# A change to a kernel

A Trainium2 kernel in Tile. Each change is traced through the code before it is run; then its result is given, and at the end why.

## The inputs

From the reference program:

~~~python
D_MODEL = 1024
BATCH = 1
SEQ = 512
DEPTH = 2
HEAD_DIM = 64
CONV_CH = D_MODEL // 4
CONV_WIDTH = 31
ATT_WIDTH = 3 * D_MODEL // 8
N_ATT_HEADS = ATT_WIDTH // HEAD_DIM
DILATION_PAIRS = ((128, 1), (512, 4), (2048, 16))
ATT_BLOCK = 128
ALIBI_MAX_EXP = 8.0
MASK_VALUE = -1e30
REC_WIDTH = 3 * D_MODEL // 8
REC_KEY_DIM = 64
REC_VAL_DIM = 64
N_REC_HEADS = REC_WIDTH // REC_VAL_DIM
REC_KEY_WIDTH = N_REC_HEADS * REC_KEY_DIM
REC_CHUNK = 64
F_TINY = 1e-30
MIX_WIDTH = CONV_CH + ATT_WIDTH + REC_WIDTH
IN_SPLITS = (CONV_CH, CONV_CH, ATT_WIDTH, ATT_WIDTH, ATT_WIDTH,
             REC_KEY_WIDTH, REC_KEY_WIDTH, REC_KEY_WIDTH, REC_WIDTH, REC_WIDTH)
IN_COLS = sum(IN_SPLITS)
D_FF = ((8 * D_MODEL // 3 + 127) // 128) * 128
FFN_CONV_WIDTH = 3
N_MOD = 6
EPS = 1e-6
CHUNK = 64
Q_BLOCK = 128
ATT_HEADS = 8
ATT_HEAD_DIM = 64
IDX_HEADS = 8
IDX_DIM = 64
TOPK_MAX = 256
ROPE_THETA = 500000.0
ROPE_FRACTION_DIV = 4
GLA_HEADS = 4
GLA_DK = 128
GLA_DV = 256
GLA_TAU = 16.0
def setup_inputs(seed=0):
    out = dict(first_inputs(seed))
    for name, value in second_inputs(seed + 1).items():
        if name != "x":
            out[name + "_2"] = value
    return out
def setup_inputs(seed=0):
    import zlib
    import numpy as np
    out = dict(_drawn_inputs(seed))
    spreads = {}
    factors = {'norm1_w': 3.302,
     'conv_a_b': 8.0,
     'ln_a_w': 6.109,
     'ln_a_b': 8.0,
     'lb_gamma': 4.219,
     'rec_norm_w': 5.41,
     'gla_w_gate_2': 2.768,
     'gla_b_gate_2': 6.17,
     'gla_norm_g_2': 8.0,
     'b_mix_out_2': 2.726,
     'conv_b_2': 5.939,
     'norm2_w': 2.877}
    for name, (base, spread) in spreads.items():
        noise = np.random.default_rng([zlib.crc32(name.encode()), seed]).standard_normal(out[name].shape)
        drawn = base * np.exp(spread * noise) if base else spread * noise
        out[name] = __import__('jax').numpy.asarray(drawn.astype(out[name].dtype))
    for name, factor in factors.items():
        out[name] = (out[name] * factor).astype(out[name].dtype)
    return out
~~~

## The kernel

This version passes the check below. Parts that the changes do not touch are left out, as marked.

~~~python
import itertools
import math
from contextlib import ExitStack, contextmanager
import numpy as np
import concourse.bass as bass
import concourse.tile as tile
from concourse import mybir
F32 = mybir.dt.float32
F32R = mybir.dt.float32r
I32 = mybir.dt.int32
U8 = mybir.dt.uint8
AF = mybir.ActivationFunctionType
OP = mybir.AluOpType
PSUM = bass.MemoryType.PSUM
D = 1024
S = 512
# ... lines 17 to 19 left out
FF = 2816
NF = FF // 128
ALPHA = 4.0 ** 0.25
SLOPES = [float(np.float32(2.0 ** (-8.0 * i / 6))) for i in range(1, 7)]
OPEN = (4, 7, 8, 0, 2, 1, 3, 16)
FILL = (100, 115)
HEADS = 93
LAG = 2
# ... lines 28 to 34 stand in the diff
IQ, GQ, AQ, AK, GR, GB, GA = 1, 5, 9, 13, 17, 25, 33
FIRST_UP = (0, NF, 1)
MIX2 = (40, 16, 8, 40, 38, 40, 96)
BANKS = {"p": 4, "s": 2, "t": 1, "o": 1}
LNEXP = "natural_log_exp_and_others"
HALF = (slice(0, 256), slice(256, 512))
FULL = slice(0, 512)
def _cols(v):
    v = np.asarray(v)
    return np.ascontiguousarray(v.reshape(-1, 128).T)
def _pack_cm(w):
    K, C = w.shape
# ... lines 47 to 50 left out
VEC1 = (("b_ada", 48), ("norm1_w", 8), ("norm2_w", 8), ("conv_a_w", 62), ("conv_a_b", 2),
# ... lines 52 to 64 left out
def _constants():
# ... lines 66 to 75 left out
    c["sib"] = m
# ... lines 77 to 79 left out
    mult = (ad <= 64) * 1 + ((ad % 4 == 0) & (ad <= 256)) * 1 + ((ad % 16 == 0) & (ad <= 1024)) * 1
    t = np.zeros((6, 128, 896), np.float32)
    for h in range(6):
        with np.errstate(divide="ignore"):
            t[h] = np.where(mult > 0, -SLOPES[h] * ad + np.log(np.maximum(mult, 1)), NEG)
# ... lines 85 to 90 left out
def host_inputs(inp):
# ... lines 92 to 107 left out
    a["w1cm"] = np.stack([_pack_cm(cm[l]) for l in range(2)])
    a["w1open"] = a["w1cm"][0, OPEN, :, :].transpose(2, 1, 0, 3)
# ... lines 110 to 157 left out
    a.update(_constants())
# ... lines 159 to 173 left out
def part(g, n):
    yield from itertools.islice(g, n)
# ... lines 176 to 178 left out
def delay(g, n, cost):
    for _ in range(n):
        yield cost
    return (yield from g)
# ... lines 183 to 191 left out
def late(g, n, f):
    yield from itertools.islice(g, n)
    f()
    return (yield from g)
class Net:
    def __init__(self, tc, I, out, es):
        self.tc, self.nc, self.I, self.out = tc, tc.nc, I, out
        self.n = 0
        self.other = self.pinned = self.unpin = None
# ... lines 201 to 207 stand in the diff
        self.wp = pool("wts")
        self.hp = pool("hid")
        self.ps = pool("psum", space=PSUM)
        self.xd = es.enter_context(tc.tile_pool(name="xd", bufs=1, space=bass.MemoryType.DRAM))
        self.ident = self.one(self.cp, [128, 128], "ident")
        self.bones = self.one(self.cp, [128, 128], "bones")
        self.ones = self.one(self.cp, [128, 128], "ones")
        nc.vector.memset(self.ones, 1.0)
    def tile(self, pool, shape, tag, bufs, dt=F32):
        self.n += 1
        return pool.tile(shape, dt, name=f"{tag}_{self.n}", tag=tag, bufs=bufs)
    def one(self, pool, shape, name, dt=F32):
        return pool.tile(shape, dt, name=name, tag=name, bufs=1)
# ... lines 221 to 229 left out
    def bank(self, tag="p", shape=None):
        return self.tile(self.ps, shape or [128, S], tag, BANKS[tag])
    def load_x(self, src):
        self.xp = self.tc.alloc_tile_pool(name="x", bufs=1, side="right", reuse_waits="tile")
# ... lines 234 to 238 left out
    def store_x(self):
        self.n += 1
        d = self.xd.tile([128, NT, S], F32, name=f"xd{self.n}", tag="xd", bufs=1)
# ... lines 242 to 244 left out
    def split(self, H, L, src, eng=None):
        self.nc.scalar.copy(H, src)
        (eng or self.nc.vector).tensor_sub(L, src, H.bitcast(F32))
    def weights(self, src, pool=None):
        n, m = src.shape[1:]
        step = 512 // m
        out = []
        for i in range(0, n, step):
            c = min(step, n - i)
            raw = self.tile(self.wp, [128, step, m], "wraw", 4)
            self.nc.sync.dma_start(raw[:, :c], src[:, i:i + c])
            H = self.tile(pool or self.wp, [128, step, m], "wH", 4 if pool else 6, F32R)
            L = self.tile(pool or self.wp, [128, step, m], "wL", 4 if pool else 6, F32R)
# ... lines 258 to 266 left out
    def dense(self, src, xs, order=None):
        return drain(self.dense_steps(src, xs, order))
    def dense_tm(self, src, xs):
        return drain(self.dense_tm_steps(src, xs))
    def dense_steps(self, src, xs, order=None):
        order = order or range(len(xs))
        p = self.bank()
        K = len(xs)
        for k0 in range(0, K, 8):
            k1 = min(K, k0 + 8)
            w = self.weights(src[:, k0:k1])
            for i in range(k0, k1):
                k = order[i]
                self.mm3(p, w[k - k0], xs[k], i == 0, i == K - 1)
                self.tick()
                yield 0.65
        return p
    def tm_step(self, p, t, k, w, xs):
        x = xs[k]
        tk = slice(t * 128, t * 128 + 128)
        ins = self.mm3(p[t // 2][:, t % 2], (x[0][:, tk], x[1][:, tk]), w, k == 0 and t % 2 == 0, k == 7,
                       skip_group_check=True)
        if k == 0:
            if t % 2:
                self.after(ins, self.opened)
            self.opened = ins
    def dense_tm_steps(self, src, xs):
        p = [self.bank(shape=[128, 2, 256]) for _ in range(2)]
# ... lines 295 to 302 left out
    def turn(self, P, srcs, xs, order, norm, starts={}):
        K = len(xs)
        order = order or range(K)
# ... lines 306 to 309 left out
        for a, sl in enumerate(HALF):
            for i, (ct, w) in enumerate(zip(srcs, last)):
                p = self.bank(TURN[a][i], [128, 256])
                for n, k in enumerate(order):
                    self.mm3(p, w[k], (xs[k][0][:, sl], xs[k][1][:, sl]), n == 0, n == K - 1)
                    if a == 1 and i == 0 and n == 6:
                        norm.begin(0)
                        norm.emit(0, range(3))
                norm.take(ct, p, sl)
        norm.emit(0, range(3, 8))
        ps = [self.bank() for _ in starts]
        for a, sl in enumerate(HALF):
            for k in range(8):
                if a == 0 and k == TURN_AT:
                    norm.begin(1)
                    norm.emit(1, range(8))
                if starts:
                    x = norm.hs[k]
# ... lines 328 to 330 left out
    def after(self, ins, first):
        self.tc.add_manual_dep(getattr(ins, "ins", ins), getattr(first, "ins", first).name,
                               mybir.DependencyInfo(mybir.DependencyClass.NoSync, mybir.DependencyReason.DATA),
                               reason="bank opened")
    def behind(self, ins):
        if self.gate is not None:
            self.after(ins, self.gate)
# ... lines 338 to 346 left out
    def table(self, ins):
        self.other = ins
    def lnexp(self):
        self.pinned = self.nc.scalar.preload_act_table_set(LNEXP)
        if self.other is not None:
            self.after(self.pinned, self.other)
    def sigmoid(self, out, src, **kw):
        ins = self.nc.scalar.activation(out, src, AF.Sigmoid, **kw)
        if self.unpin is not None:
            self.after(ins, self.unpin)
            self.unpin = None
        self.table(ins)
    def act(self, out, src, func, **kw):
        ins = self.nc.scalar.activation(out, src, func, **kw)
        if self.pinned is not None:
            self.after(ins, self.pinned)
        self.unpin = ins
    def rsqrt(self, pool, tag, bufs, p, eps, scale, shape=None):
        r = self.tile(pool, shape or list(p.shape), tag, bufs)
        self.act(r, p, AF.Ln, bias=self.epst(eps)[:p.shape[0]], scale=scale)
# ... lines 367 to 374 stand in the diff
        N, nc = self.N, self.N.nc
        self.update(k, p, sl)
        if k == 0:
            nc.scalar.square(self.acc[:, sl], N.x[k][:, sl])
        else:
            q = N.tile(self.P, [128, S], "y", 4)
            nc.scalar.square(q[:, sl], N.x[k][:, sl])
# ... lines 382 to 387 stand in the diff
    def emit(self, a, ks):
        N, nc, sl = self.N, self.N.nc, HALF[a]
        for k in ks:
            if a == 0:
                self.hs.append(N.hidden())
            H, L = (t[:, sl] for t in self.hs[k])
            x, w = N.x[k][:, sl], self.w[:, k:k + 1]
            if self.sh is None:
                nc.vector.scalar_tensor_tensor(x, x, w, self.r, op0=OP.mult, op1=OP.mult)
                N.split(H, L, x)
            else:
                sh = self.sh[:, k:k + 1]
                t = N.tile(self.P, [128, S], "y", 4)[:, :256]
                nc.vector.scalar_tensor_tensor(t, x, w, self.r, op0=OP.mult, op1=OP.mult)
                nc.scalar.activation(H, t, AF.Identity, bias=sh)
                nc.vector.scalar_tensor_tensor(L, t, sh, H.bitcast(F32), op0=OP.add, op1=OP.subtract)
def silu_c(N, P, pool):
    nc = N.nc
    c = N.one(pool, [128, D], "c")
    row = N.one(P, [1, D], "crow")
    s = N.one(P, [1, D], "csig")
    nc.sync.dma_start(row, N.I["c"])
    N.sigmoid(s, row)
    nc.vector.tensor_mul(row, row, s)
    for i in range(2):
        p = N.bank("o")
# ... lines 414 to 420 stand in the diff
        w = N.tile(pool, [128, D], "ada", bufs)
        nc.sync.dma_start(w, N.I["w_ada"][l, j])
# ... lines 423 to 429 stand in the diff
    o = OFF1[name][0]
    w = N.one(N.cp, [128, 8], f"gw{which}")
    nc.vector.scalar_tensor_tensor(w, mod[:, sc:sc + 8], 1.0, vec[:, o:o + 8], op0=OP.add, op1=OP.mult)
    return w, mod[:, sh:sh + 8]
def conv_pad(N, P, pv, pg):
    nc = N.nc
    g = N.tile(P, [128, S], "tmp", N.ntmp)
    N.sigmoid(g, pg)
    pad = N.tile(P, [128, S + 30], "pad", 2)
    nc.gpsimd.memset(pad[:, :15], 0.0)
    nc.gpsimd.memset(pad[:, S + 15:], 0.0)
    nc.vector.tensor_mul(pad[:, 15:S + 15], pv, g)
    return pad
# ... lines 443 to 456 stand in the diff
    p = N.bank("s")
    for i in range(2):
        nc.tensor.matmul(p, N.ones, ys[i], start=i == 0, stop=i == 1)
    sq = []
    for i in range(2):
        nc.vector.scalar_tensor_tensor(ys[i], p, -1.0 / 256, ys[i], op0=OP.mult, op1=OP.add)
        q = N.tile(P, [128, S], "tmp", N.ntmp)
        nc.scalar.square(q, ys[i])
        sq.append(q)
    yield 2
    p = N.bank("s")
    for i in range(2):
        nc.tensor.matmul(p, N.ones, sq[i], start=i == 0, stop=i == 1)
    r = N.rsqrt(P, "tmp", N.ntmp, p, EPS, 1.0 / 256)
    w0, b0 = OFF1["ln_a_w"][0], OFF1["ln_a_b"][0]
    for i in range(2):
        nc.vector.tensor_mul(ys[i], ys[i], r)
        nc.vector.tensor_scalar(ys[i], ys[i], vec[:, w0 + i:w0 + i + 1], vec[:, b0 + i:b0 + i + 1],
                                op0=OP.mult, op1=OP.add)
def conv_silu(N, P, ys):
    for i in range(2):
        g = N.tile(P, [128, S], "tmp", N.ntmp)
        N.sigmoid(g, ys[i])
        N.nc.vector.tensor_mul(ys[i], ys[i], g)
def values(N, P, ps, vt, g):
    v = N.tile(P, [128, 4, 256], "V", N.nv)
    for t in range(4):
        N.nc.scalar.copy(v[:, t], ps[t])
    vt[g] = v
def head_values(N, P, vt, h):
# ... lines 487 to 490 left out
    nc.scalar.copy(v[:, :, :64], src)
    nc.gpsimd.tensor_sub(v[:, :, 64:], src, v[:, :, :64].bitcast(F32))
    return v
def weighted_values(N, P, v, SH, SL, dst, n=4):
    nc = N.nc
    o = N.bank("o", [128, 256])
# ... lines 497 to 500 left out
    nc.scalar.copy(lo, o[64:128])
# ... lines 502 to 506 left out
class Recurrence:
    def __init__(self, N, P, vec, l, sib):
        self.N, self.P, self.vec = N, P, vec
        self.sib = sib
        nc = N.nc
        o = OFF1["lb_gamma"][0]
        g0, g1 = vec[:, o:o + 6], vec[:, o + 6:o + 12]
        self.lb = self.oml = None
        if l == 1:
            lb = N.one(P, [128, 6], "lb")
            oml = N.one(P, [128, 6], "oml")
            m = N.one(P, [128, 6], "lbm")
            e0 = N.one(P, [128, 6], "lbe0")
            nc.vector.tensor_max(m, g0, g1)
            nc.vector.tensor_sub(e0, g0, m)
            nc.vector.tensor_sub(lb, g1, m)
            N.act(e0, e0, AF.Exp)
            N.act(lb, lb, AF.Exp)
            nc.vector.tensor_add(e0, e0, lb)
            nc.vector.reciprocal(e0, e0)
            nc.vector.tensor_mul(lb, lb, e0)
            nc.vector.tensor_scalar(oml, lb, -1.0, 1.0, op0=OP.mult, op1=OP.add)
            self.lb, self.oml = lb, oml
        self.q, self.fk, self.done = {}, {}, set()
    def queries(self, p, j):
        N, P, nc = self.N, self.P, self.N.nc
# ... lines 533 to 537 left out
    def gates(self, p, j, i):
        N, P, nc = self.N, self.P, self.N.nc
        if i == 0:
            self.fk[j] = N.tile(P, [128, 2, S], "rF", 2), N.tile(P, [128, 2, S], "rK", 2)
        F, K = self.fk[j]
        f, k = F[:, i], K[:, 1 - i]
        N.sigmoid(f, p)
        N.sigmoid(k, p, scale=-1.0)
        if self.lb is not None:
            c = slice(2 * j + i, 2 * j + i + 1)
            nc.vector.tensor_scalar(f, f, self.oml[:, c], self.lb[:, c], op0=OP.mult, op1=OP.add)
            nc.vector.tensor_scalar(k, k, self.oml[:, c], None, op0=OP.mult)
        if i == 1:
            nc.vector.tensor_scalar(F, F, 1e-30, None, op0=OP.max)
            self.done.add(j)
    def products(self, K, Q, blocks):
        N = self.N
        ps, at = [N.bank("s") for _ in range(2)], 0
        for ks, qs in blocks:
            w = qs.stop - qs.start
            for p, r in zip(ps, (slice(0, 64), slice(64, 128))):
# ... lines 559 to 561 left out
    def start(self, j):
        N, P, nc = self.N, self.P, self.N.nc
        q, (F, K) = self.q.pop(j), self.fk.pop(j)
        s = N.tile(P, [128, S], "tmp", N.ntmp)
        nc.vector.tensor_add(s, K[:, 0], K[:, 1])
        Q = N.tile(P, [128, 2, S], "rW", 2)
        nc.vector.tensor_mul(Q, F, q[:, None, :].to_broadcast([128, 2, S]))
        T = [F]
# ... lines 570 to 574 left out
        blk = [slice(128 * i, 128 * i + 128) for i in range(4)]
        ps = self.products(s, q, [(b, b) for b in blk])
        acc = N.tile(P, [128, 2, 4, 128], "rW", 2)
        for e in range(2):
            nc.scalar.copy(acc[:, e], ps[e].rearrange("p (b t) -> p b t", b=4))
        return Q, K, T, acc
    def operands(self, n, Q, K):
        N, m = self.N, S // (2 * n)
        view = lambda t, d: pattern(t, 0, (d, 2), (2 * n, m), (1, n))
        out = []
        for t in (K, Q):
            x = N.tile(self.P, [128, S], "rS", 5)
            N.nc.scalar.copy(view(x, n), view(t, S + n))
# ... lines 588 to 594 left out
    def level(self, lev, Q, K, T, acc):
        nc, n = self.N.nc, LEVELS[lev]
        f, b = slice(0, 64), slice(64, 128)
        ops = self.operands(n, Q, K)
        self.grow(n, Q, K, T[lev])
        yield 1
        blk = [slice(128 * i, 128 * i + 128) for i in range(4)]
        ps = self.products(*ops, [(x, x) for x in blk])
# ... lines 603 to 609 stand in the diff
    def cross(self, Q, K, T, acc):
        N, P = self.N, self.P
        blk = [slice(128 * i, 128 * i + 128) for i in range(4)]
        ops = self.operands(128, Q, K)
        self.grow(128, Q, K, T[7])
        yield None
        cr = self.products(*ops, [(blk[i], blk[i ^ 1]) for i in range(4)])
        ops = self.operands(256, Q, K)
        W = []
        def near(h):
            W.append([weight_tiles(N, P) for _ in range(2)])
            for e, (SH, SL) in enumerate(W[h]):
                for c in range(2):
                    i = 2 * h + c
                    N.split(SH[:, i, blk[c]], SL[:, i, blk[c]], acc[:, e, i])
                    N.split(SH[:, i, blk[1 - c]], SL[:, i, blk[1 - c]], cr[e][:, blk[i]])
        near(0)
        for h in range(2):
# ... lines 628 to 630 left out
            far = self.products(*ops, [(blk[k0 + i], slice(256 * h, 256 * h + 256)) for i in range(2)])
# ... lines 632 to 634 left out
    def pair(self, j, vt, o):
        N, P = self.N, self.P
        yield from ready_when(lambda: j in self.done, 1)
        x = self.start(j)
        yield 1
        for lev in range(len(LEVELS)):
            yield from self.level(lev, *x)
            yield 1
        yield from ready_when(lambda: j // 2 in vt, 1)
        v = [head_values(N, P, vt, 2 * j + e) for e in range(2)]
        a = 0
        for W in self.cross(*x):
            yield 1
            if W is None:
# ... lines 649 to 653 left out
    def finish(self, o, pg, mixed):
        N, P, nc = self.N, self.P, self.N.nc
# ... lines 656 to 658 left out
        p = N.bank("s")
        nc.tensor.matmul(p, N.bones, sq, start=True, stop=True)
# ... lines 661 to 664 left out
def q_part(N, P, q, odd, scale):
    nc = N.nc
    r = slice(64, 128) if odd else slice(0, 64)
    o = slice(0, 64) if odd else slice(64, 128)
    qs = N.tile(P, [128, S], *N.qtag, F32R)
    N.behind(nc.scalar.activation(qs[r], q[r], AF.Copy, scale=scale))
    nc.vector.scalar_tensor_tensor(qs[o], q[r], scale, qs[r].bitcast(F32), op0=OP.mult, op1=OP.subtract)
    return qs, r
def low_keys(N, P):
    N.kz = [N.one(P, [128, S], f"kz{e}", F32R) for e in range(2)]
    for e, t in enumerate(N.kz):
        N.nc.gpsimd.memset(t[64 - 64 * e:128 - 64 * e].bitcast(F32), 0.0)
def qk_parts(N, P, q, k, odd, scale):
    nc = N.nc
    qs, r = q_part(N, P, q, odd, scale)
    o = slice(0, 64) if odd else slice(64, 128)
    ks = N.tile(P, [128, S], *N.ktag, F32R)
    N.behind(nc.scalar.copy(ks[r], k[r]))
    N.behind(nc.scalar.copy(ks[o], k[r]))
# ... lines 684 to 686 left out
def softmax_rows(N, P, p, bias, w):
# ... lines 688 to 690 left out
    nc.vector.tensor_tensor_reduce(s, p[:, :w], bias, -1.0, 3e38, op0=OP.add, op1=OP.min, accum_out=st[:, 0:1])
    N.act(s, s, AF.Exp, scale=-1.0, bias=st[:, 0:1], accum_out=st[:, 1:2])
    nc.vector.reciprocal(st[:, 2:3], st[:, 1:2])
    nc.vector.tensor_scalar(s, s, st[:, 2:3], None, op0=OP.mult)
    return s
def transpose_probs(N, s, nk, qt, SH, SL):
    nc = N.nc
    p = N.bank("t", [128, 4, 128])
    for kt in range(nk):
        nc.tensor.transpose(p[:, kt], s[:, 128 * kt:128 * kt + 128], N.ident)
    o = slice(128 * (qt % 2), 128 * (qt % 2) + 128)
    N.split(SH[:, :nk, o], SL[:, :nk, o], p[:, :nk])
def attention_head(N, P, q, k, vt, h, out, bias, e, causal):
# ... lines 704 to 707 left out
    for a in range(2):
# ... lines 709 to 713 left out
        for t in (2 * a, 2 * a + 1):
            tk = slice(128 * t, 128 * t + 128)
            n = t + 1 if causal else 4
            w, wm = 128 * n, max(256, 128 * n)
            p = N.bank("s")
            nc.tensor.matmul(p[:, :wm], qh[:, tk], kh[:, :wm], start=True, stop=False)
            nc.tensor.matmul(p[:, :wm], qh[:, tk], kl[:, :wm], start=False, stop=True)
            s = softmax_rows(N, P, p, bias(t), w)
# ... lines 722 to 731 left out
def opening(N, P, c, mod, vec):
    nc, I = N.nc, N.I
    acc = N.tile(P, [128, S], "acc", 1)
    nc.scalar.square(acc, N.x[0])
    N.lnexp()
    for k in range(1, NT):
        q = N.tile(P, [128, S], "sq", 3)
        nc.scalar.square(q, N.x[k])
        nc.vector.tensor_add(acc, acc, q)
    p = N.bank("s")
# ... lines 742 to 757 stand in the diff
        nc.scalar.activation(h[0], t, AF.Identity, bias=sh)
        nc.vector.scalar_tensor_tensor(h[1], t, sh, h[0].bitcast(F32), op0=OP.add, op1=OP.subtract)
        hs.append(h)
        for i, p in enumerate(ps):
            N.mm3(p, W[i], h, k == 0, k == 7)
    return hs, dict(zip(OPEN, ps))
def block1_layer(N, l, mod, vec, sib, src, step, hs, ready):
    nc, I = N.nc, N.I
# ... lines 766 to 773 stand in the diff
        vt, pads, qk = {}, [], {}
        orec = [N.tile(P, [128, S], "orec", 3) for _ in range(3)]
        oatt = [N.tile(P, [128, S], "oatt", 3) for _ in range(3)]
        def gates(j):
            yield from cm(4 + j, lambda p: rec.queries(p, j))
            for i in range(2):
                yield from cm(7 + 2 * j + i, lambda p: rec.gates(p, j, i))
        def vals(g):
            ps = yield from N.dense_tm_steps(I["w1tm"][l, g], hs)
            values(N, P, ps, vt, g)
        def conv_in():
            for i in range(2):
                pv = []
                yield from cm(i, pv.append)
                yield from cm(2 + i, lambda p: pads.append(conv_pad(N, P, pv[0], p)))
        def gate_out():
            for j in range(3):
                def take(p):
                    g = N.tile(P, [128, S], "sg", 3)
                    N.sigmoid(g, p)
                    o = OFF1["rec_norm_w"][0] + j
                    nc.vector.scalar_tensor_tensor(g, p, vec[:, o:o + 1], g, op0=OP.mult, op1=OP.mult)
                    sg.append(g)
                yield from cm(13 + j, take)
        def qk_in(j):
            ts = []
            for base in (16, 19):
                def take(p):
                    t = N.tile(P, [128, S], "qk", 4)
                    nc.scalar.copy(t, p)
                    ts.append(t)
                yield from cm(base + j, take)
            qk[j] = ts
        sg, ys, done = [], [None, None], set()
        mixed, first = [], {}
        order = (5, 6, 7, 0, 1, 2, 3, 4)
        chain = itertools.chain
        def heads(e):
            if e == 0:
                for j in range(3):
                    yield from rec.pair(j, vt, orec[j])
                N.lnexp()
                done.add("rec")
            yield from ready_when(lambda: "rec" in done, 1)
            for j in range(3):
                yield from ready_when(lambda: j in qk and (2 * j + e + 6) // 4 in vt, 1)
                yield from dilated_head(N, P, 2 * j + e, *qk[j], vt, oatt[j][64 * e:64 * e + 64])
                done.add((j, e))
        def conv():
            for i in range(2):
                yield from ready_when(lambda: len(pads) > i, 1)
                yield from conv_taps(N, P, vec, pads, ys, i)
            N.lnexp()
            yield from conv_norm(N, P, vec, ys)
            conv_silu(N, P, ys)
        def finish():
            mixed.extend(N.hidden() for _ in range(8))
            yield 0
            yield from ready_when(lambda: len(sg) == 3, 0.5)
            for i in range(3):
                yield from rec.finish(orec[i], sg[i], mixed[5 + i])
                yield 1
            for i in range(2):
                N.split(*mixed[i], ys[i])
            for j in range(2):
                yield from ready_when(lambda: {(j, 0), (j, 1)} <= done, 0.5)
                N.split(*mixed[2 + j], oatt[j])
        def out(ct):
            first[ct] = yield from N.dense_steps(I["w1out"][l, ct], mixed, order)
        drain(chain(gates(0), vals(0)))
        early = [out(ct) for ct in range(3)]
        fill = chain(conv_in(), gates(1), gates(2), vals(1), gate_out(), qk_in(0), vals(2), qk_in(1), qk_in(2),
                     finish(), *[part(g, 7) for g in early])
        weave((heads(0), HEADS), (delay(heads(1), LAG, 1), HEADS + LAG), (fill, FILL[l]), (delay(conv(), CONV[0], 1), CONV[1]))
        N.split(*mixed[4], oatt[2])
    step(3)
    N.load_x(src)
    def update(ct, p, sl):
        x = N.x[ct][:, sl]
# ... lines 853 to 863 stand in the diff
def block1_ffn(N, l, mod, vec, step, hs, ready, norm, starts):
    nc, I = N.nc, N.I
    def update(ct, p, sl):
# ... lines 867 to 873 stand in the diff
        vecs = [N.one(B, [128, NV1], f"vec1_{l}") for l in range(2)]
        mods = [N.one(B, [128, 48], f"mod{l}") for l in range(2)]
        sib = N.one(B, [128, 7, 128], "sib", U8)
        fn = N.one(B, [128, 8], "fnorm")
        freq = N.one(B, [128, 1], "freq")
        with N.tc.tile_pool(name="open", bufs=1, reuse_waits="tile") as P:
            c = silu_c(N, P, B)
            nc.sync.dma_start(vecs[0], I["vec1"][0])
            N.load_x(lambda k: I["x"][:, k])
            hs, ready = opening(N, P, c, mods[0], vecs[0])
            t = N.one(P, [128, 7, 128], "sibf")
            nc.sync.dma_start(t, I["sib"])
            nc.vector.tensor_copy(sib, t)
            nc.sync.dma_start(vecs[1], I["vec1"][1])
            nc.sync.dma_start(fn, I["fnorm"])
            nc.sync.dma_start(N.ident, I["ident"])
            nc.sync.dma_start(N.bones, I["bones"])
            nc.sync.dma_start(freq, I["freq"])
        def steps(g):
            def step(n):
                for _ in range(n):
                    if next(g, 0) is not None:
                        break
            return step
# ... lines 898 to 905 stand in the diff
            hs, ready = block1_layer(N, l, mods[l], vecs[l], sib, src, step, hs, ready)
            if l == 0:
                hs, ready = block1_ffn(N, l, mods[l], vecs[l], step, hs, ready,
                                       lambda: gated(N, mods[1], vecs[1], 1, "norm1_w"),
                                       {i: I["w1cm"][1, i] for i in (4, 7, 8)})
                src = N.store_x()
            else:
                return block1_ffn(N, l, mods[l], vecs[l], step, hs, ready, lambda: (fn, None), I2)
def ffn(N, hs, ready, up, dn, taps, shifts, act, bias, norm, starts, step):
    nc = N.nc
    with N.tc.tile_pool(name="ffn", bufs=1, reuse_waits="tile") as P:
        a = []
        for j in range(NF):
            ys = []
            for s in range(2):
                ct = j + NF * s
                p = ready.pop(ct) if ct in ready else N.dense(up[ct], hs)
                step(1)
                y = N.tile(P, [128, S], "y", 4)
                c = taps[:, 3 * ct:3 * ct + 3]
                mid = shifts.index(0)
                if bias is None:
                    nc.scalar.activation(y, p, AF.Copy, scale=c[:, mid:mid + 1])
                else:
                    nc.scalar.activation(y, p, AF.Identity, scale=c[:, mid:mid + 1], bias=bias[:, ct:ct + 1])
                for i, d in enumerate(shifts):
                    if d < 0:
                        nc.vector.scalar_tensor_tensor(y[:, -d:], p[:, :S + d], c[:, i:i + 1], y[:, -d:],
                                                       op0=OP.mult, op1=OP.add)
                    elif d > 0:
                        nc.vector.scalar_tensor_tensor(y[:, :S - d], p[:, d:], c[:, i:i + 1], y[:, :S - d],
                                                       op0=OP.mult, op1=OP.add)
                ys.append(y)
            N.table(nc.scalar.activation(ys[0], ys[0], act))
            nc.vector.tensor_mul(ys[0], ys[0], ys[1])
            H = N.tile(P, [128, S], "aH", NF, F32R)
            L = N.tile(P, [128, S], "aL", NF, F32R)
            N.split(H, L, ys[0], nc.gpsimd)
            a.append((H, L))
# ... lines 945 to 951 stand in the diff
MAGIC = 12582912.0
def rope_tables(N, tab, tmp, f):
    nc = N.nc
    cs, sn, ang, k = tab[:, :S], tab[:, S:], tmp[:, :S], tmp[:, S:]
    pi = k.bitcast(I32)
    nc.sync.dma_start(pi, N.I["pos"].to_broadcast([128, S]))
    yield
    nc.vector.tensor_copy(ang, pi)
    nc.vector.tensor_scalar(ang, ang, f, None, op0=OP.mult)
    yield
    nc.vector.tensor_scalar(k, ang, 1.0 / TWO_PI, MAGIC, op0=OP.mult, op1=OP.add)
# ... lines 963 to 967 left out
    for c in (c1, c2, c3):
        nc.vector.scalar_tensor_tensor(ang, k, -c, ang, op0=OP.mult, op1=OP.add)
# ... lines 970 to 972 left out
    nc.vector.tensor_scalar(ang, sn, math.pi / 2, None, op0=OP.add)
    yield
    nc.vector.tensor_scalar(k, ang, top, None, op0=OP.is_gt)
    nc.vector.scalar_tensor_tensor(ang, k, -TWO_PI, ang, op0=OP.mult, op1=OP.add)
    nc.vector.tensor_scalar(cs, ang, -top, top, op0=OP.max, op1=OP.min)
    yield
    ins = nc.scalar.activation(tab, tab, AF.Sin)
    N.after(ins, N.other)
    N.table(ins)
    N.tabs = N.xd.tile([128, 2, S], F32, name="tabs", tag="tabs", bufs=1)
    nc.sync.dma_start(N.tabs.rearrange("p a b -> p (a b)"), tab)
class Rope:
    def __init__(self, N, P, tab):
        self.N = N
        self.cs, self.sn = tab[:, 0], tab[:, 1]
        self.ys = [N.one(P, [128, S], f"swap{i}") for i in range(3)]
        for y in self.ys:
            N.nc.gpsimd.memset(y, 0.0)
        self.n = 0
    def begin(self, x):
        y = self.ys[self.n % len(self.ys)]
# ... lines 994 to 998 left out
    def end(self, x, y):
        N, nc = self.N, self.N.nc
        for ins in (nc.vector.tensor_mul(x, x, self.cs), nc.vector.tensor_mul(y, y, self.sn)):
            N.after(ins, N.product)
        nc.vector.tensor_add(x, x, y)
def rotated(N, P, src, hs, rope, out, ready=None):
    for j in range(4):
        p = ready.pop(0) if ready else (yield from N.dense_steps(src[j], hs))
        x = N.tile(P, [128, S], "X", 8)
        N.nc.scalar.copy(x, p)
# ... lines 1009 to 1013 left out
def index_parts(N, P, p, rope):
    nc = N.nc
    mc = N.tile(P, [128, S], "tmp", N.ntmp)
    nc.scalar.copy(mc, p)
# ... lines 1018 to 1022 left out
    p = N.bank("t", [128, 4, 32])
# ... lines 1024 to 1026 left out
    nc.vector.tensor_scalar(w8, p[:, :, :8], 8.0 ** -0.5, None, op0=OP.mult)
    end = rope.begin(mc)
    kH = N.tile(P, [128, S], *N.ktag, F32R)
    def keys():
        end()
        for kl, r in zip(N.kz, (slice(0, 64), slice(64, 128))):
            nc.scalar.copy(kH[r], mc[:64])
            nc.vector.tensor_sub(kl[r], mc[:64], kH[:64].bitcast(F32))
    return glr, w8, kH, keys
def stacked(N, out, src, low):
    nc = N.nc
    for i, l in enumerate((0,) + low):
# ... lines 1039 to 1041 left out
        else:
            nc.scalar.copy(o, src)
def index_scores(N, P, iq, w8, kH, sc):
    nc = N.nc
    for h in range(8):
        yield from ready_when(lambda: len(iq) > h // 2, 1)
        qs, _ = q_part(N, P, iq[h // 2], h % 2, 0.125)
        for t in range(1, 4):
            w = 128 * (t + 1)
            tk = slice(128 * t, 128 * t + 128)
            p = N.bank("s")
# ... lines 1053 to 1056 left out
            if h == 0:
                nc.vector.tensor_scalar(sc[t][:, :w], y[:, :w], w8[:, t, 0:1], None, op0=OP.mult)
            else:
                nc.vector.scalar_tensor_tensor(sc[t][:, :w], y[:, :w], w8[:, t, h:h + 1], sc[t][:, :w],
                                               op0=OP.mult, op1=OP.add)
# ... lines 1062 to 1065 left out
def top_keys(N, P, sc):
    nc = N.nc
    for t in range(1, 4):
# ... lines 1069 to 1075 left out
        nc.vector.tensor_scalar(s, s, -1.5e30, NEG, op0=OP.is_gt, op1=OP.mult)
def sparse_attention(N, P, aq, ak, vt, bias, outs):
    def heads(e):
        for j in range(4):
            if j not in out:
                out[j] = N.tile(P, [128, S], "tmp", N.ntmp)
            yield from attention_head(N, P, aq[j], ak[j], vt, 2 * j + e, out[j][64 * e:64 * e + 64],
                                      lambda t: bias[t][:, :128 * t + 128], e, True)
            done.add((j, e))
# ... lines 1085 to 1089 left out
class Gla:
    def __init__(self, N, P, l, tri, chunks, vec):
        self.N, self.P, self.l, self.tri, self.chunks, self.vec = N, P, l, tri, chunks, vec
        self.kd, self.q, self.vt, self.o, self.outs = [], [], [], [], []
    def decays(self, glr):
        N, P, nc = self.N, self.P, self.N.nc
# ... lines 1096 to 1102 left out
        for t in range(4):
            p = N.bank("o")
# ... lines 1105 to 1107 left out
            N.act(y, y, AF.Exp, scale=-1.0)
            N.act(y, y, AF.Ln, bias=N.epst(1.0))
# ... lines 1110 to 1113 left out
        total = N.bank("t", [8, S])
        for t in range(4):
            H, L = (N.tile(P, [128, S], "tmp", N.ntmp, F32R) for _ in range(2))
            N.split(H, L, la[t])
            p = N.bank("o")
# ... lines 1119 to 1123 left out
            N.act(y, p, AF.Exp, scale=1.0 / 16)
# ... lines 1125 to 1127 left out
        N.act(e, total, AF.Exp, scale=1.0 / 16)
        yield 1
        p = N.bank("t", [128, 4, 8])
# ... lines 1131 to 1133 left out
        nc.scalar.copy(self.et, p)
    def keys(self, hs):
        for g in range(2):
            ps = yield from self.N.dense_tm_steps(self.N.I["w2tm"][self.l, g], hs)
# ... lines 1138 to 1140 left out
    def queries(self, hs):
        N = self.N
        for h in range(4):
            p = yield from N.dense_steps(N.I["w2cm"][self.l, GQ + h], hs)
            y = N.tile(self.P, [128, S], "G", 16)
            N.nc.scalar.activation(y, p, AF.Copy, scale=128.0 ** -0.5)
            self.q.append(y)
    def values(self, hs):
        N, P, nc = self.N, self.P, self.N.nc
        for h in range(4):
            ps = yield from N.dense_tm_steps(N.I["w2tm"][self.l, 2 + h], hs)
# ... lines 1152 to 1155 left out
            nc.vector.tensor_scalar(m, m, 1.0 / 256, None, op0=OP.mult)
            nc.gpsimd.tensor_sub(v, v, m[:, :, None].to_broadcast([128, 4, 256]))
            self.vt.append(v)
    def scan(self):
        N, P, nc = self.N, self.P, self.N.nc
# ... lines 1161 to 1163 left out
        for c in range(8):
            t, r = c // 2, slice(64 * (c % 2), 64 * (c % 2) + 64)
            new = [N.tile(P, [128, 2, 256], "st", 4) for _ in range(2)]
            for h in range(4):
                p = N.bank("s", [128, 256])
                mm(p, self.kd[t][r, 128 * h:128 * h + 128], self.vt[h][r, t], start=True, stop=True)
                s = new[h // 2][:, h % 2]
                if c == 0:
                    nc.scalar.copy(s, p)
                else:
                    nc.vector.scalar_tensor_tensor(s, st[h // 2][:, h % 2], self.et[:, h, c:c + 1], p,
                                                   op0=OP.mult, op1=OP.add)
# ... lines 1176 to 1186 left out
        N, nc = self.N, self.N.nc
# ... lines 1188 to 1192 left out
        N.gate = nc.scalar.copy(self.o[h][:, :, tk], self.bank[:, h])
    def norm(self, a, h):
        N, P, nc = self.N, self.P, self.N.nc
        o = self.o[h][:, :, HALF[a]]
        sq = N.tile(P, [128, 2, 256], "tmp", N.ntmp)
        nc.scalar.square(sq, o)
        nc.vector.tensor_add(sq[:, 0], sq[:, 0], sq[:, 1])
        p = N.bank("s", [128, 256])
        nc.tensor.matmul(p, N.ones, sq[:, 0], start=True, stop=True)
        r = N.rsqrt(P, "lo", 2, p, LN_EPS, 1.0 / 256)
        nc.gpsimd.tensor_mul(o, o, r[:, None, :].to_broadcast([128, 2, 256]))
    def gated(self, hs):
        N, P, nc = self.N, self.P, self.N.nc
        N.soon(3, lambda: [self.norm(1, h) for h in range(2)])
        N.soon(6, lambda: [self.norm(1, h) for h in range(2, 4)])
        for k in range(8):
            p = yield from N.dense_steps(N.I["w2cm"][self.l, GR + k], hs)
            g = N.tile(P, [128, S], "tmp", N.ntmp)
            N.sigmoid(g, p)
            gn = self.vec[:, OFF2["gla_norm_g"][0] + k:OFF2["gla_norm_g"][0] + k + 1]
            nc.vector.scalar_tensor_tensor(g, p, gn, g, op0=OP.mult, op1=OP.mult)
            nc.vector.tensor_mul(g, g, self.o[k // 2][:, k % 2])
            H = N.tile(P, [128, S], "G", 16, F32R)
            L = N.tile(P, [128, S], "G", 16, F32R)
            N.split(H, L, g, nc.gpsimd)
            self.outs.append((H, L))
class DeepNorm:
    def __init__(self, N, P, bias, g, b, out=None):
        self.N, self.P, self.bias, self.g, self.b, self.out = N, P, bias, g, b, out
        self.hs = []
        if bias is not None:
            for k in range(NT):
                N.nc.scalar.activation(N.x[k], N.x[k], AF.Identity, scale=ALPHA, bias=bias[:, k:k + 1])
        self.c, self.a1, self.a2 = (N.tile(P, [128, S], "y", 4) for _ in range(3))
    def take(self, k, p, sl):
        N, P, nc = self.N, self.P, self.N.nc
        x, c, a1, a2 = N.x[k][:, sl], self.c[:, sl], self.a1[:, sl], self.a2[:, sl]
        if k == 0:
            scale = ALPHA if self.bias is None else 1.0
            nc.vector.scalar_tensor_tensor(x, x, scale, p, op0=OP.mult, op1=OP.add)
            pc = N.bank("s")
            nc.tensor.matmul(pc, N.ones, x, start=True, stop=True)
            nc.scalar.mul(c, pc, 1.0 / 128)
            nc.vector.tensor_sub(x, x, c)
            for j in range(1, NT):
                nc.vector.scalar_tensor_tensor(N.x[j], N.x[j], scale, c, op0=OP.mult, op1=OP.subtract)
            nc.scalar.square(a2, x)
            nc.gpsimd.tensor_copy(a1, x)
        else:
            nc.vector.tensor_add(x, x, p)
            q = N.tile(P, [128, S], "y", 4)[:, sl]
            nc.scalar.square(q, x)
            nc.gpsimd.tensor_add(a1, a1, x)
            nc.vector.tensor_add(a2, a2, q)
    def begin(self, a):
        N, P, nc = self.N, self.P, self.N.nc
        p = [N.bank("s", [128, 256]) for _ in range(2)]
        for t, acc in zip(p, (self.a1, self.a2)):
# ... lines 1251 to 1256 left out
        N.act(r, r, AF.Ln, bias=N.epst(LN_EPS))
        N.act(r, r, AF.Exp, scale=-0.5)
    def emit(self, a, ks):
        N, nc, sl = self.N, self.N.nc, HALF[a]
# ... lines 1261 to 1273 left out
def block2(N, hs, ready, out):
    nc, I = N.nc, N.I
    N.ntmp, N.vbufs, N.nv = 4, 2, 4
    N.qtag, N.ktag = ("qs", 2), ("ks", 2)
    with N.tc.tile_pool(name="b2", bufs=1) as B:
        tri = N.one(B, [128, 128], "tri", F32R)
        with N.tc.tile_pool(name="tri", bufs=1) as P:
# ... lines 1281 to 1292 left out
        for l in range(2):
            vec = N.tile(B, [128, NV2], "vec2", 1)
            nc.sync.dma_start(vec, I["vec2"][l])
            V = lambda n: vec[:, OFF2[n][0]:OFF2[n][1]]
            src = N.store_x()
            N.drop_x()
            with N.tc.tile_pool(name="mix2", bufs=1, reuse_waits="tile") as P:
                chain = itertools.chain
# ... lines 1301 to 1333 left out
                drain(chain(gla.gated(hs), att_values(), gates_b()))
# ... lines 1335 to 1351 left out
            with N.tc.tile_pool(name="turn", bufs=1, reuse_waits="tile") as Q:
                N.lnexp()
                norm = DeepNorm(N, Q, V("b_mix_out"), V("ln1_g"), V("ln1_b"))
                for ct in range(6):
                    norm.take(ct, N.dense(I["w2out"][l, ct], mixed), FULL)
                ready = N.turn(Q, {ct: I["w2out"][l, ct] for ct in (6, 7)}, mixed, None, norm,
                               {i: I["w2up"][l, i] for i in FIRST_UP})
            hs, ready = ffn(N, norm.hs, ready, I["w2up"][l], I["w2dn"][l], V("conv_w"), (-2, -1, 0),
# ... lines 1360 to 1364 left out
def build(tc, I, out):
    with ExitStack() as es:
        N = Net(tc, I, out, es)
        hs, ready = block1(N, second_starts(I, 0))
        block2(N, hs, ready, out)
        N.drop_x()
def kernel(**inputs):
# ... lines 1372 to 1374 left out
    arrays, I = {}, {}
    for name, a in host_inputs(inputs).items():
        arrays["in_" + name] = a
        I[name] = nc.dram_tensor("in_" + name, a.shape, mybir.dt.from_np(a.dtype), kind="ExternalInput").ap()
# ... lines 1379 to 1384 left out
~~~

## The check

Each version is built for the chip and then run in the instruction-level simulator with its race detector on. The run must end, and the outputs must be finite and agree with the reference within bounds. A version can fail by a data race, a semaphore race, a deadlock, NaN or inf, wrong values, a read of memory that it has not written, or a refusal by the build. The simulator fills memory that was never written with NaN and refuses most reads of bytes that still belong to an earlier tile. Tile gives a tile its slot at its first write; tiles of one tag take their slots in the order in which the code first writes them, while other ready work may be reordered; a deadlock over slots is found when the kernel is built.

## Change 1, to the kernel above

~~~diff
--- before.py
+++ after.py
@@ -28,7 +28,7 @@
 OPEN_TAGS = "ppppssto"
 TURN = ("ot", "pp")
 TURN_AT = 3
-CONV = (0, 210)
+CONV = (0, 150)
 LEVELS = (1, 2, 4, 8, 16, 32, 64)
 NEG = -1e30
 ROPE_LAG = 10
@@ -201,7 +201,7 @@
         self.ntmp, self.vbufs, self.nv = 4, 2, 3
         self.qtag = self.ktag = ("rS", 5)
         self.pending = []
-        self.gate = None
+        self.gate = self.level = None
         nc = self.nc
         pool = lambda name, **k: es.enter_context(tc.tile_pool(name=name, bufs=1, **k))
         self.cp = pool("const")
@@ -367,8 +367,8 @@
         self.act(r, r, AF.Exp, scale=-0.5)
         return r
 class RmsNorm:
-    def __init__(self, N, P, update, w, sh):
-        self.N, self.P, self.update, self.w, self.sh = N, P, update, w, sh
+    def __init__(self, N, P, update, affine):
+        self.N, self.P, self.update, self.affine = N, P, update, affine
         self.acc = N.tile(P, [128, S], "y", 4)
         self.hs, self.r = [], None
     def take(self, k, p, sl):
@@ -382,6 +382,8 @@
             nc.vector.tensor_add(self.acc[:, sl], self.acc[:, sl], q[:, sl])
     def begin(self, a):
         N = self.N
+        if a == 0:
+            self.w, self.sh = self.affine()
         p = N.bank("s", [128, 256])
         N.nc.tensor.matmul(p, N.ones, self.acc[:, HALF[a]], start=True, stop=True)
         self.r = N.rsqrt(self.P, "rs", 2, p, EPS, 1.0 / D)
@@ -414,7 +416,7 @@
         nc.tensor.matmul(p, N.ones[0:1], row[:, S * i:S * i + S], start=True, stop=True)
         nc.scalar.copy(c[:, S * i:S * i + S], p)
     return c
-def ada(N, l, c, mod, vec, order, pool, bufs):
+def ada(N, l, c, mod, order, pool, bufs, vec=None):
     nc = N.nc
     for j in order:
         yield
@@ -423,7 +425,9 @@
         ins = nc.vector.scalar_tensor_tensor(w, w, 1.0, c, op0=OP.mult, op1=OP.mult, accum_out=mod[:, j:j + 1])
         if bufs == 1:
             N.after(ins, N.product)
-        nc.vector.tensor_add(mod[:, j:j + 1], mod[:, j:j + 1], vec[:, j:j + 1])
+    if vec is not None:
+        cols = slice(order[0], order[-1] + 1)
+        nc.vector.tensor_add(mod[:, cols], mod[:, cols], vec[:, cols])
 def gated(N, mod, vec, which, name):
     nc = N.nc
     sh, sc = (0, 8) if which == 1 else (24, 32)
@@ -443,14 +447,17 @@
 def conv_taps(N, P, vec, pads, ys, i):
     nc = N.nc
     pad = pads[i]
-    y = N.tile(P, [128, S], "cv", 2)
+    y = N.bank("t")
     w0, b0 = OFF1["conv_a_w"][0] + 31 * i, OFF1["conv_a_b"][0] + i
     nc.scalar.activation(y, pad[:, :S], AF.Identity, scale=vec[:, w0:w0 + 1], bias=vec[:, b0:b0 + 1])
     for j in range(1, 31):
         yield 1
         w = vec[:, w0 + j:w0 + j + 1]
-        nc.vector.scalar_tensor_tensor(y, pad[:, j:j + S], w, y, op0=OP.mult, op1=OP.add)
-    ys[i] = y
+        ins = nc.vector.scalar_tensor_tensor(y, pad[:, j:j + S], w, y, op0=OP.mult, op1=OP.add)
+        if N.level is not None:
+            N.after(ins, N.level)
+    ys[i] = N.tile(P, [128, S], "cv", 2)
+    nc.scalar.copy(ys[i], y)
 def conv_norm(N, P, vec, ys):
     nc = N.nc
     yield 1
@@ -603,7 +610,8 @@
         for e in range(2):
             p = ps[e].rearrange("p (b t) -> p b t", b=4)
             if n < 64:
-                nc.vector.copy_predicated(acc[:, e], self.sib[:, lev, None, :].to_broadcast([128, 4, 128]), p)
+                self.N.level = nc.vector.copy_predicated(
+                    acc[:, e], self.sib[:, lev, None, :].to_broadcast([128, 4, 128]), p)
             else:
                 nc.scalar.copy(acc[f, e, :, 64:], p[f, :, 64:])
                 nc.scalar.copy(acc[b, e, :, :64], p[b, :, :64])
@@ -742,16 +750,19 @@
     nc.tensor.matmul(p, N.ones, acc, start=True, stop=True)
     r = N.rsqrt(P, "rs", 1, p, EPS, 1.0 / D)
     ps = [N.bank(t) for t in OPEN_TAGS]
-    steps = ada(N, 0, c, mod, vec, [j for k in range(8) for j in (k, 8 + k)], P, 6)
+    steps = ada(N, 0, c, mod, [j for k in range(8) for j in (k, 8 + k)], P, 6)
     next(steps)
     o = OFF1["norm1_w"][0]
+    wb = N.tile(P, [128, 8], "wb", 1)
+    nc.vector.scalar_tensor_tensor(wb, vec[:, 8:16], 1.0, vec[:, o:o + 8], op0=OP.add, op1=OP.mult)
     hs = []
     for k in range(NT):
         for _ in range(2):
             next(steps, None)
         W = N.weights(I["w1open"][k])
         w, sh = N.tile(P, [128, 1], "w1", 2), mod[:, k:k + 1]
-        nc.vector.scalar_tensor_tensor(w, mod[:, 8 + k:9 + k], 1.0, vec[:, o + k:o + k + 1], op0=OP.add, op1=OP.mult)
+        nc.scalar.activation(w, mod[:, 8 + k:9 + k], AF.Identity, scale=vec[:, o + k:o + k + 1], bias=wb[:, k:k + 1])
+        nc.scalar.activation(sh, sh, AF.Identity, bias=vec[:, k:k + 1])
         t = N.tile(P, [128, S], "nt", 2)
         nc.vector.scalar_tensor_tensor(t, N.x[k], w, r, op0=OP.mult, op1=OP.mult)
         h = N.hidden()
@@ -766,8 +777,9 @@
     N.drop_x()
     with N.tc.tile_pool(name="mix1", bufs=1, reuse_waits="tile") as P:
         def cm(i, take):
-            p = ready.pop(i) if i in ready else (yield from N.dense_steps(I["w1cm"][l, i], hs))
-            step(1)
+            new = i not in ready
+            p = (yield from N.dense_steps(I["w1cm"][l, i], hs)) if new else ready.pop(i)
+            step(new)
             take(p)
         rec = Recurrence(N, P, vec, l, sib)
         low_keys(N, P)
@@ -853,11 +865,12 @@
         nc.vector.scalar_tensor_tensor(x, p, mod[:, 16 + ct:17 + ct], x, op0=OP.mult, op1=OP.add)
     with N.tc.tile_pool(name="turn", bufs=1, reuse_waits="tile") as P:
         N.lnexp()
-        norm = RmsNorm(N, P, update, *gated(N, mod, vec, 2, "norm2_w"))
+        norm = RmsNorm(N, P, update, lambda: gated(N, mod, vec, 2, "norm2_w"))
         for ct in range(6):
             if ct < 3:
                 drain(early[ct])
             norm.take(ct, first.pop(ct) if ct < 3 else N.dense(I["w1out"][l, ct], mixed, order), FULL)
+            step(2)
         ready = N.turn(P, {ct: I["w1out"][l, ct] for ct in (6, 7)}, mixed, order, norm,
                        {i: I["w1up"][l, i] for i in FIRST_UP})
     return norm.hs, ready
@@ -867,7 +880,7 @@
         x = N.x[ct][:, sl]
         nc.vector.scalar_tensor_tensor(x, p, mod[:, 40 + ct:41 + ct], x, op0=OP.mult, op1=OP.add)
     return ffn(N, hs, ready, I["w1up"][l], I["w1dn"][l], vec[:, OFF1["conv_f_w"][0]:OFF1["conv_f_w"][1]],
-               (-1, 0, 1), AF.Gelu, None, lambda P: RmsNorm(N, P, update, *norm()), starts, step)
+               (-1, 0, 1), AF.Gelu, None, lambda P: RmsNorm(N, P, update, norm), starts, step)
 def block1(N, I2):
     nc, I = N.nc, N.I
     with N.tc.tile_pool(name="b1", bufs=1) as B:
@@ -898,8 +911,9 @@
         def tables():
             yield from rope_tables(N, N.tile(B, [128, D], "ada", 1), c, freq)
         src = lambda k: I["x"][:, k]
-        work = itertools.chain(ada(N, 0, c, mods[0], vecs[0], range(16, 48), B, 1),
-                               ada(N, 1, c, mods[1], vecs[1], range(48), B, 1),
+        parts = [(0, 16), (16, 24), (24, 40), (40, 48)]
+        work = itertools.chain(*[ada(N, l, c, mods[l], range(*r), B, 1, vecs[l])
+                                 for l, r in [(0, r) for r in parts[1:]] + [(1, r) for r in parts]],
                                [None] * 50, tables())
         step = steps(work)
         for l in range(2):
@@ -945,7 +959,9 @@
         N.lnexp()
         norm = norm(P)
         for ct in range(NT - 1):
-            norm.take(ct, N.dense(dn[ct], a), FULL)
+            p = N.dense(dn[ct], a)
+            step(1)
+            norm.take(ct, p, FULL)
         ps = N.turn(P, {NT - 1: dn[NT - 1]}, a, None, norm, starts)
     return norm.hs, ps
 TWO_PI = 2.0 * math.pi
~~~

### Trace

1. Hunks in order.
 - `CONV = (0, 150)`: weave pacing of `conv()`.
 - `self.gate = self.level = None`: new attribute on Net.
 - `RmsNorm` takes `affine` and calls it in `begin(0)`.
 - `ada`: the bias add moves from per column to once per part, and only with `vec`.
 - `conv_taps`: accumulator moves from tag "cv" to PSUM `N.bank("t")` (one slot), taps ordered after `N.level`, then a ScalarE copy to a "cv" tile.
 - `level`: stores the `copy_predicated` in `N.level`.
 - `opening`: new tile "wb" [128, 8]; `w` and `sh` now made on ScalarE.
 - `cm`: `step(new)`.
 - `step(2)` after each of six takes; lambda for `gated`; `norm` passed on in `block1_ffn`.
 - `work`: `ada` cut into parts.
 - `step(1)` per down projection in `ffn`.

2. Operands of `conv_taps`. The bank is [128, 512] fp32, 2048 bytes, exactly one bank. ScalarE `activation` writes fp32 to it. Each tap is a VectorE `scalar_tensor_tensor` with `pad[:, j:j + S]` in SBUF and `y` in PSUM. The Trainium skill's PSUM page allows VectorE one tensor input from PSUM, a pointer scalar not counted, and fp32 writes from both engines. Input and output `y` are the same pattern, elementwise in place. `conv_norm` feeds `ys[i]` to matmul, which needs SBUF; `ys[i] = N.tile(P, [128, S], "cv", 2)` with `nc.scalar.copy(ys[i], y)` supplies that. Legal.

3. Can the single "t" slot deadlock? The accumulator spans 30 yields, so another stream can ask for "t" in between. The printed asker in this layer is `transpose_probs`, and the body of `dilated_head` is left out. Suppose the code order is conv0's bank, then an attention transpose bank, then conv0's remaining taps. The transpose waits for the release of conv0's bank, so for taps 1..30 and the copy. A cycle needs one of those to depend on the transpose.
 A tap reads `pad`, `vec` and `y`, and follows `N.level`. That instruction is in `Recurrence.level`. `heads(0)` runs all three `rec.pair` before `done.add("rec")`, and both head streams wait for "rec" before attention. So every `copy_predicated` precedes every transpose in code and depends on none. `pads` come from the projections and `conv_pad`. The copy writes a "cv" tile, of which there are only two for two slots in this pool, so it waits for no release. No edge returns to the transpose.

4. The reverse: conv1's "t" bank waits for transposes emitted earlier. Each of those is filled and read by `N.split` inside one `transpose_probs` call without a yield, so its readers all precede conv1's bank in code. The chain conv0, transposes, conv1 is linear. Later `TURN = ("ot", "pp")` asks for "t" after `weave` has finished. It drains the same way.

5. `N.level` edges. In layer 0, taps emitted before the first level find `None` and skip the edge. In layer 1 early taps see a layer 0 instruction, already earlier in code. Both ends are VectorE instructions, and the edge always points backward. Nothing here changes data order; Tile still tracks `y` for the ScalarE writer, VectorE taps and ScalarE copy, and separates engines in the bank.

6. `ada` counted by hand. Each iteration yields before its column, so n calls finish n−1 columns; the part's add runs in the same call that does the last column, before the next part's first yield. The bare yields are `None`, so `step(n)` makes n calls.
 Layer 0: `cm` is used 9 (gates) + 4 (conv) + 3 + 6 = 22 times, 8 of them in `ready`, so `step(new)` gives 14 calls. `step(3)` gives 17: 16 columns, 16..31. First `update` needs 16..23 with bias: part (16, 24) closes at call 9. Good.

7. `gated(…, 2, …)` needs 24..39 with bias, closed at call 25. The lambda is now run in `begin(0)`, inside `turn`, after six `step(2)`: 17 + 12 = 29 calls. The part is complete. `update` in the FFN needs 40..47, closed at call 33; the 44 FFN calls pass that, reaching 73, and the seven new ones reach 80.

8. Layer 1's norm1 needs `mods[1]` 0..15: 32 + 16 columns, call 49, well before `begin(0)` at about 80. Layer 1: three of the 22 are in `ready`, so 19 calls, then 3, giving 102. Columns 16..23 need call 57 and all 80 columns need call 81. Every read of `mods` after `opening` finds biased columns.

9. Does `tables()` still finish? The fifty `None` occupy calls 81..130, and tables start at call 131. The old count ended at 22 + 3 + 44 + 22 + 3 + 44 = 138; the new one ends at 102 + 12 + 51 = 165. Eight calls sufficed before, now there are 35. It starts only after all `ada` reads of `c`, which it overwrites.

10. `opening`. Order is 0, 8, 1, 9, …; one `next` reaches the first yield, and two per k finish columns k and 8+k. Without `vec` they are raw. `wb = (b + 1)·norm1_w`, and `w = mod·norm1_w + wb` equals the former (mod + b + 1)·norm1_w. `sh` gains `vec[:, k]` in place before its first use as bias. The bias columns are 0..7 and 8..15, matching the old `vec[:, j:j + 1]`. Parts for layer 0 begin at 16, so nothing is added twice. `wb` reads `vecs[0]`, whose DMA precedes. The ScalarE write then pointer read of `sh` is a same-engine dependence that Tile orders.

11. Affine plumbing. `self.w` and `self.sh` are set in `begin(0)`; `turn` calls that before `emit(0, …)` and before `begin(1)`. The inner `norm` in `block1_ffn` is the lambda parameter, returning either `gated(...)` or `(fn, None)`. No unset attribute is read. The "gw" tiles are reused as slots only after their earlier readers.

12. Added `step` calls in the turn emit DMA to the one "ada" tile and a VectorE reduction after `N.product`, an instruction already emitted. No later matmul is awaited. `wb` adds 32 bytes of data per partition; growth is negligible.

13. Weighing: the riskiest new access is the long-lived "t" bank; it closes because no tap depends on a transpose: the recurrence instructions in `N.level` that taps follow precede attention through `"rec" in done`. The mod columns close by count. Remaining doubt lies in the left-out users of "t". A pass is expected.

Verdict before the run: it passes the check (chance of passing: 86 in 100).

### Result

The version passed the check.

## Why change 1 passed

A near version read memory that it had not written, or went out of bounds:

~~~text
RuntimeError: Attempt to read data for sbuf tensor mod0_78 (id: 11) accessed memory that's partially uninitialized
~~~

From that version to this one:

~~~diff
--- before.py
+++ after.py
@@ -368,6 +368,6 @@
         return r
 class RmsNorm:
-    def __init__(self, N, P, update, w, sh):
-        self.N, self.P, self.update, self.w, self.sh = N, P, update, w, sh
+    def __init__(self, N, P, update, affine):
+        self.N, self.P, self.update, self.affine = N, P, update, affine
         self.acc = N.tile(P, [128, S], "y", 4)
         self.hs, self.r = [], None
@@ -383,4 +383,6 @@
     def begin(self, a):
         N = self.N
+        if a == 0:
+            self.w, self.sh = self.affine()
         p = N.bank("s", [128, 256])
         N.nc.tensor.matmul(p, N.ones, self.acc[:, HALF[a]], start=True, stop=True)
@@ -857,5 +859,5 @@
         weave((heads(0), HEADS), (delay(heads(1), LAG, 1), HEADS + LAG), (fill, FILL[l]), (delay(conv(), CONV[0], 1), CONV[1]))
         N.split(*mixed[4], oatt[2])
-    step(4)
+    step(3)
     N.load_x(src)
     def update(ct, p, sl):
@@ -864,9 +866,10 @@
     with N.tc.tile_pool(name="turn", bufs=1, reuse_waits="tile") as P:
         N.lnexp()
-        norm = RmsNorm(N, P, update, *gated(N, mod, vec, 2, "norm2_w"))
+        norm = RmsNorm(N, P, update, lambda: gated(N, mod, vec, 2, "norm2_w"))
         for ct in range(6):
             if ct < 3:
                 drain(early[ct])
             norm.take(ct, first.pop(ct) if ct < 3 else N.dense(I["w1out"][l, ct], mixed, order), FULL)
+            step(2)
         ready = N.turn(P, {ct: I["w1out"][l, ct] for ct in (6, 7)}, mixed, order, norm,
                        {i: I["w1up"][l, i] for i in FIRST_UP})
@@ -878,5 +881,5 @@
         nc.vector.scalar_tensor_tensor(x, p, mod[:, 40 + ct:41 + ct], x, op0=OP.mult, op1=OP.add)
     return ffn(N, hs, ready, I["w1up"][l], I["w1dn"][l], vec[:, OFF1["conv_f_w"][0]:OFF1["conv_f_w"][1]],
-               (-1, 0, 1), AF.Gelu, None, lambda P: RmsNorm(N, P, update, *norm()), starts, step)
+               (-1, 0, 1), AF.Gelu, None, lambda P: RmsNorm(N, P, update, norm), starts, step)
 def block1(N, I2):
     nc, I = N.nc, N.I
~~~

The easiest break is the modulation columns of `mods[0]`. `gated(N, mod, vec, 2, "norm2_w")` reads `mod[:, sc:sc + 8]` with sc = 32, and hands out `mod[:, sh:sh + 8]` with sh = 24, so columns 24..39 must be written and biased. By the code, n calls of the work generator finish n−1 columns, and `step(new)` makes only 14 calls in layer 0.

The near version made four more calls and built the norm eagerly, with `*gated(...)`. At 18 calls, 17 columns stood, 16..32; columns 33..39 were unwritten. The simulator refused a partly unwritten `mod0_78`. The message names no instruction, but by the count only `gated`'s `scalar_tensor_tensor` reads an unwritten column of `mods[0]`.

In this version `self.w, self.sh = self.affine()` runs only `if a == 0` in `begin`. `turn` calls that after the loop with `step(2)` six times: 14 + 3 + 12 = 29 calls, 28 columns, 16..43. The part (24, 40), bias add included, closes at call 25. The first residual update needs only columns 16..23, closed at call 9.

The rule is the message's: unwritten bytes may not be read by an instruction such as this `scalar_tensor_tensor`. The counts come from the code, where emission order fixes which writes exist before the read. The pass says nothing about a chip run (not run).

The trace in hindsight. Steps 6 and 7 decided it: 17 calls before the turn, 29 at `begin(0)`, against 25 needed. Recounted, 73, 80, 102 and 165 calls also hold, as does the earlier total of 138. Step 13 ranked the "t" bank as riskiest, while the near run shows the `mods[0]` columns were the tight count; step 7 had closed them. Step 3 rested on the left-out body of `dilated_head`, step 9 on left-out lines of `rope_tables`, and step 12 on the left-out assignment of `N.product`. The pass settles that the build found no slot deadlock on "t" and that the rope tables were ready.

To carry over. When a change lowers how often a background generator is stepped, recount finished columns at each read of its output, and note whether that read is emitted at construction or deferred until after the added steps.
